# A change to a kernel

A Trainium2 kernel in raw Bass. Each change is traced through the code before it is run; then its result is given, and at the end why.

## The inputs

From the reference program:

~~~python
D_MODEL = 1024
BATCH = 1
SEQ = 512
DEPTH = 1
GRID_W = 64
CTX_LEN = 256
MIX_W = D_MODEL
NA_HEADS = 8
NA_HEAD_DIM = 64
NA_W = NA_HEADS * NA_HEAD_DIM
NA_KH = 8
NA_KW = 16
SGU_GROUPS = 8
SGU_W = MIX_W - NA_W
SGU_GROUP_DIM = SGU_W // SGU_GROUPS
SGU_CHUNK = 128
IN_COLS = 3 * NA_W + 2 * SGU_W
N_GROUPS = 4
EXPERTS_PER_GROUP = 4
N_EXPERTS = N_GROUPS * EXPERTS_PER_GROUP
TOP_K = 2
D_EXPERT = D_MODEL // 2
N_MOD = 6
EPS = 1e-6
DEPTH_2 = 2
D_MIX = D_MODEL
D_CONV = D_MIX // 4
D_LRU = D_MIX // 4
D_ATTN = D_MIX // 2
CONV_KERNEL = 31
LRU_HEADS = 4
LRU_HEAD_DIM = D_LRU // LRU_HEADS
LRU_CONV = 4
LRU_C = 8.0
HEAD_DIM = 64
N_Q_HEADS = D_ATTN // HEAD_DIM
N_KV_HEADS = 2
GQA_REP = N_Q_HEADS // N_KV_HEADS
KV_DIM = N_KV_HEADS * HEAD_DIM
WINDOW = 128
BLOCK = 128
REL_BUCKETS = 32
REL_MAX_DIST = 128
D_FF = 2816
ALPHA = (2.0 * DEPTH_2) ** 0.25
BETA = (8.0 * DEPTH_2) ** -0.25
LN_EPS = 1e-5
D_IN = 2 * D_CONV + 2 * D_LRU + D_ATTN + 2 * KV_DIM
def setup_inputs(seed=0):
    out = dict(first_inputs(seed))
    for name, value in second_inputs(seed + 1).items():
        if name != "x":
            out[name + "_2"] = value
    return out
def setup_inputs(seed=0):
    import zlib
    import numpy as np
    out = dict(_drawn_inputs(seed))
    spreads = {}
    factors = {'q_gain': 8.0,
     'k_gain': 8.0,
     'rpb': 8.0,
     'sgu_ln': 200.0,
     'sgu_b': 200.0,
     'out_gain': 16.587,
     'rg_b': 200.0,
     're_b': 200.0,
     'conv_dw_b_2': 8.0,
     'conv_ln_g_2': 3.138,
     'conv_ln_b_2': 8.0,
     'lru_conv_b_2': 3.857,
     'lru_ba_2': 64.0,
     'lru_bx_2': 31.638,
     'attn_sinks_2': 23.436,
     'rg_w': 2.889,
     're_w': 3.533,
     'w1': 2.746,
     'rel_bias_2': 2.782}
    for name, (base, spread) in spreads.items():
        noise = np.random.default_rng([zlib.crc32(name.encode()), seed]).standard_normal(out[name].shape)
        drawn = base * np.exp(spread * noise) if base else spread * noise
        out[name] = __import__('jax').numpy.asarray(drawn.astype(out[name].dtype))
    for name, factor in factors.items():
        out[name] = (out[name] * factor).astype(out[name].dtype)
    return out
~~~

## The kernel

This version passes the check below. Parts that the changes do not touch are left out, as marked.

~~~python
import concourse.bass as bass
from concourse import mybir
from contextlib import ExitStack
import numpy as np
import math
f32 = mybir.dt.float32
f32r = mybir.dt.float32r
ALU = mybir.AluOpType
ACT = mybir.ActivationFunctionType
AX = mybir.AxisListType
ds = bass.ds
P = 128
SEQ = 512
D = 1024
KC = D // P
TB = SEQ // P
HALF = 512
LAYERS = 2
D_FF = 2816
FC = D_FF // P
# ... lines 21 to 29 left out
CONV_K = 31
LRU_K = 4
LRU_C = 8.0
QH = 8
BAND = 2 * P
NEG = -1e30
REL_BUCKETS = 32
REL_MAX_DIST = 128
DIST = 3 * P
CTX = 256
CB_ = CTX // P
EPS = 1e-6
NCOL = 5
NB_ROWS = 8
GRID = 64
KW = 16
RP = 2 * GRID - 1
NDR = 15
WCOLS = 32
QCOLS = 16
WIN = NB_ROWS * WCOLS
W_FROM = [0, 8, 24, 32]
W_KIND = [0, 1, 1, 2]
GROUPS, EPG, EXPERTS = 4, 4, 16
D_EXP = 512
MAX_BLOCKS = 23
N_WIN = 4 * 7
ADA_WHOLE = KC // 2
N_FIRST = N_WIN + 8
class Tile:
    def __init__(self, at, pairs=0):
        self.at, self.pairs, self.slot = at, pairs, at % 2
    def plus(self, n):
        return self.at + n + 2 * self.pairs
    def loads(self):
        return 16 * (self.at // 2 + 1) + 16 * self.pairs
class DistanceRows:
    def __init__(self, nc, room, sem, A, PS):
        self.nc, self.A, self.PS = nc, A, PS
        self.rows = nc.dram_tensor("dist_rows", [QH, P, DIST], f32, kind="Internal").ap()
# ... lines 70 to 72 left out
        self.loaded, self.widened, self.product, self.ready, self.stored = [sem("dist_" + n) for n in ("loaded", "widened", "product", "ready", "stored")]
    def loads(self, sp):
        sp.dma_start(self.bucket_hot, self.A["bucket_hot"]).then_inc(self.loaded, 16)
        sp.dma_start(self.relb, self.A["rel_bias_2"]).then_inc(self.loaded, 16)
        sp.dma_start(self.mask, self.A["distance_mask"]).then_inc(self.loaded, 16)
# ... lines 78 to 94 left out
def shared(nc, ctx):
    S = Shared()
    sb = lambda n, shape, dt=f32: ctx.enter_context(nc.sbuf_tensor(n, shape, dt))
    sem = lambda n: ctx.enter_context(nc.semaphore(n))
    S.xtok = sb("xtok", [P, TB, D])
    S.xT_hi = sb("xT_hi", [P, KC, SEQ], f32r)
    S.xT_lo = sb("xT_lo", [P, KC, SEQ], f32r)
    S.raw = sb("w_raw", [P, 4, D])
    S.whi = sb("w_part_hi", [P, 2, D], f32r)
    S.wlo = sb("w_part_lo", [P, 2, D], f32r)
    S.ident = sb("identity", [P, P])
    S.PS = ctx.enter_context(nc.psum_tensor("PS", [P, 8, 512], f32))
    S.w_loaded = [sem("w_loaded0"), sem("w_loaded1")]
    S.w_hi, S.w_lo, S.w_used = sem("w_hi_ready"), sem("w_lo_ready"), sem("w_used")
    return S
def first_block(nc, ctx0, S, A, stop=None):
    xtok, xT_hi, xT_lo, raw, whi, wlo, ident, PS = S.xtok, S.xT_hi, S.xT_lo, S.raw, S.whi, S.wlo, S.ident, S.PS
    w_loaded, w_hi, w_lo, w_used = S.w_loaded, S.w_hi, S.w_lo, S.w_used
    ctx = ctx0.enter_context(ExitStack())
    own_sems = []
    def sem(n):
        own_sems.append(nc.alloc_semaphore(n))
        return own_sems[-1]
    def sb(c, n, shape, dt=f32):
        return c.enter_context(nc.sbuf_tensor(n, shape, dt))
# ... lines 120 to 123 left out
    def split_hi(t):
        nc.scalar.wait_ge(w_loaded[t.slot], t.loads())
        if t.plus(-1) > 0:
            nc.scalar.wait_ge(w_used, t.plus(-1))
        nc.scalar.activation(whi[:, t.slot, :], raw[:, t.slot, :], ACT.Copy).then_inc(w_hi, 1)
    def split_lo(t):
        nc.vector.wait_ge(w_hi, t.plus(1))
        nc.vector.tensor_tensor(wlo[:, t.slot, :], raw[:, t.slot, :], whi[:, t.slot, :].bitcast(f32), ALU.subtract).then_inc(w_lo, 1)
    def product(out, a, a_at, b, b_at, first, last):
        nc.tensor.matmul(out, a[0][a_at], b[0][b_at], start=first, stop=False)
        nc.tensor.matmul(out, a[0][a_at], b[1][b_at], start=False, stop=False)
        return nc.tensor.matmul(out, a[1][a_at], b[0][b_at], start=False, stop=last)
    W = (whi, wlo)
    XT = (xT_hi, xT_lo)
    ga_row = sb(ctx, "ga_row", [P, D])
    modT = sb(ctx, "modT", [P, 2, KC, 2])
    eps6 = sb(ctx, "eps6", [P, 1])
    ssum = sb(ctx, "sum_of_squares", [P, 8])
    tmp = sb(ctx, "evac_tmp1", [P, 2, SEQ])
    out_gT = sb(ctx, "out_gainT", [P, KC])
    v_rows = nc.dram_tensor("v_rows", [SEQ, HALF], f32, kind="Internal").ap()
    ys = nc.dram_tensor("expert_rows", [MAX_BLOCKS * P, D], f32, kind="Internal").ap()
    xs_rows = nc.dram_tensor("slot_rows", [(MAX_BLOCKS + 1) * P, D], f32, kind="Internal").ap()
    s_in, s_c, s_cb, s_scb = sem("x_loaded"), sem("c_loaded"), sem("c_silu"), sem("c_bcast")
    ADA_LOADS = ((0, 4), (4, 8), (8, 12), (12, 14), (14, 16))
    s_aw = [sem(f"ada_w{k}") for k in range(len(ADA_LOADS))]
    s_brow, s_x = sem("ada_bias_rows"), sem("x_in")
    s_cl, a_hi, a_lo, a_used = sem("c_parts"), sem("ada_hi"), sem("ada_lo"), sem("ada_used")
    s_rows, s_wide, s_out, s_xn = sem("ada_rows"), sem("ada_spread"), sem("ada_out"), sem("x_normed")
# ... lines 153 to 163 left out
    late_rows = nc.dram_tensor("late_rows", [4, D], f32, kind="Internal").ap()
# ... lines 165 to 174 left out
    with nc.Block() as block:
        @block.sync
        def _(sp):
            sp.dma_start(c2[:, :, :], A["cT"]).then_inc(s_c, 16)
            for i, (q0, q1) in enumerate(ADA_LOADS):
                if i == 1:
                    sp.dma_start(xtok[:, :, :], A["x"][0].rearrange("(b p) d -> p b d", p=P)).then_inc(s_x, 16)
                sec, k0 = q0 // KC, q0 % KC
                sp.dma_start(wada[:, q0:q1, :], A["w_ada"][0, k0 * P:(k0 + q1 - q0) * P, sec * D:(sec + 1) * D].rearrange("(k p) n -> p k n", p=P)).then_inc(s_aw[i], 16)
            for n in range(2):
                w_in_tile(sp, n)
            sp.dma_start(xn[:, TB:, :], A["ctx"][0].rearrange("(b p) d -> p b d", p=P)).then_inc(s_ctx, 16)
        @block.gpsimd
        def _(pool):
            nc.gpsimd.memset(sc4[:, :, 2:4], 0.0)
            nc.gpsimd.memset(eps6[:, :], EPS)
            pool.drain().then_inc(s_rps, 1)
# ... lines 192 to 228 left out
        def _(dve):
            V = nc.vector
            def section_out(n):
                dve.wait_ge(s_wide, n + 1)
                src = PS[:, rows_bank[n], 0:2 * KC].rearrange("p (c v) -> p c v", v=2)
# ... lines 234 to 284 left out
    ug = sb(keep, "u_gelu", [P, TB, HALF])
    vs = sb(keep, "vs_tok", [P, TB, HALF])
# ... lines 287 to 291 left out
    sqb = raw[:, 2:4, :].rearrange("p a n -> p (a n)").rearrange("p (b n) -> p b n", n=HALF)
# ... lines 293 to 301 left out
    HC = (hc_hi, hc_lo)
    def chunk(i):
        kc, of_ctx = i % KC, i // KC
        src = PS[:, 4 + kc // 2, kc % 2 * CTX:(kc % 2 + 1) * CTX] if of_ctx else PS[:, kc, :]
        parts = (hc_hi[:, kc, :], hc_lo[:, kc, :]) if of_ctx else (xT_hi[:, kc, :], xT_lo[:, kc, :])
        return src, modT[:, 0, kc, of_ctx:of_ctx + 1], modT[:, 1, kc, of_ctx:of_ctx + 1], parts, tmp[:, kc % 2, 0:src.shape[-1]]
    def modulate_act(act, i):
        src, b, s, (hi, _), full = chunk(i)
# ... lines 310 to 315 left out
        nc.scalar.activation(hi, src, ACT.Identity, bias=b, scale=s).then_inc(hi1, 1)
    def modulate_dve(dve, i):
        src, b, s, (hi, lo), full = chunk(i)
# ... lines 319 to 328 left out
    late = ((3, 0.0), (4, 1.0), (5, 0.0), (2, 0.0))
# ... lines 330 to 348 left out
    with nc.Block() as block:
# ... lines 350 to 389 left out
        def _(pe):
# ... lines 391 to 394 left out
            for n in range(N_WIN):
                g, kp = n // 4, n % 4
# ... lines 397 to 412 left out
                src, nb = (XT, TB) if g < NCOL else (HC, CB_)
# ... lines 414 to 474 left out
        def _(dve):
# ... lines 476 to 503 left out
            def vs_norm(step):
# ... lines 505 to 508 left out
                if step == 1:
# ... lines 510 to 512 left out
                    V.tensor_copy(ssum[:, 0:TB], sqb[:, 1, 0:2 * TB].rearrange("p (b v) -> p b v", v=2)[:, :, 1]).then_inc(lnv, 1)
# ... lines 514 to 523 left out
            def late_sum(p):
# ... lines 525 to 534 left out
                if kc == KC - 1:
                    dve.drain().then_inc(s_rows, 1)
            def late_row(n):
                s = LATE_TURN[n]
                dve.wait_ge(s_wide, 2 + s + 1)
                dve.wait_ge(s_brow, 32 + 16 * len(late))
                V.scalar_tensor_tensor(late_sums[s % 2][late_on(s), 0:D], PS[late_on(s), late_banks(n), :].rearrange("p a n -> p (a n)"), late[s][1], late_bias[late_on(s), :], ALU.add, ALU.add)
                dve.drain().then_inc(s_out, 1)
            for g in range(7):
                for kp in range(4):
# ... lines 545 to 560 left out
                    if g == 5:
                        dve.wait_ge(ev_a, kp + 1)
# ... lines 563 to 583 left out
    S.distance_rows = DistanceRows(nc, raw, sem, A, PS)
    PAIRS_ = 2 * 8
    prob = k_tok[:, 0:4, :].rearrange("p (s i) n -> p s i n", i=2)
    pT = sqb.rearrange("p (s i) (j q) -> p s i j q", i=2, q=P)
    ona = q_tok
# ... lines 589 to 591 left out
    MERGE_ROWS = [2, 3, 0, 1]
    s_vp = sem("v_windows_odd")
    def value_rows(queue, b):
        for j in range(2):
            src = bass.AP(v_rows.tensor, (4 * j * GRID + W_FROM[b]) * HALF, [[GRID * HALF, 4], [HALF, WCOLS], [1, HALF]])
            queue.dma_start(v_win[b][:, j * HALF:(j + 1) * HALF], src).then_inc((s_vw, s_vp)[b // 2], 16)
# ... lines 598 to 603 stand in the diff
            nc.gpsimd.memset(zero[:, :], 0.0).then_inc(s_own, 1)
            pool.drain()
            for c in range(4):
                pool.wait_ge(ev_a, 4 + c + 1)
                for p in range(2):
# ... lines 609 to 619 left out
            nc.gpsimd.memset(vs[:, 0:2, :], 0.0).then_inc(s_z, 1)
            pool.wait_ge(s_vp, 16 * 4)
        @block.sync
        def _(sp):
            S.distance_rows.loads(sp)
            for b in range(2):
                value_rows(sp, b)
            sp.dma_start(ga_row[:, :], late_rows[3, :].partition_broadcast(P)).then_inc(s_lst, 16)
            S.distance_rows.stores(sp)
            for n in range(2):
                w_out_tile(sp, n)
            sp.wait_ge(s_z, 1)
            sp.dma_start(ys[MIN_BLOCKS * P:, :].rearrange("(j p) d -> p j d", p=P),
                         vs[:, 0:2, :].rearrange("p a n -> p (a n)").unsqueeze(1).to_broadcast([P, MAX_BLOCKS - MIN_BLOCKS, D])).then_inc(s_zd, 16)
            sp.wait_ge(s_zd, 16)
            sp.wait_ge(s_lst, 80)
# ... lines 636 to 705 left out
        def _(act):
# ... lines 707 to 722 left out
            for u in range(PAIRS_):
# ... lines 724 to 728 left out
                nc.scalar.activation(pT[:, u % 2, 0, :, :].rearrange("p j q -> p (j q)"), PS[:, 4, :], ACT.Copy).then_inc(a_pt, 1)
# ... lines 730 to 732 left out
                if u == TB:
                    act.drain()
                    nc.scalar.activation(ssum[:, 0:TB], ssum[:, 0:TB], ACT.Sqrt, bias=eps6[:, 0:1], scale=1.0 / HALF).then_inc(sgr, 1)
        @block.vector
        def _(dve):
# ... lines 738 to 758 left out
            def finish(u):
                h = u // 2
                dve.wait_ge(a_o, u + 1)
                at = u % 2 * 2
                V.tensor_tensor(ona[:, at:at + 2, h * HD:(h + 1) * HD], PS[:, 6 + u % 2, 0:2 * P].rearrange("p (b d) -> p b d", d=P)[:, :, h % 2 * HD:(h % 2 + 1) * HD],
                                dn[:, u % 4, :].unsqueeze(2).to_broadcast([P, 2, HD]), ALU.mult).then_inc(a_oo, 1)
# ... lines 765 to 784 left out
            for u in range(PAIRS_):
# ... lines 786 to 792 left out
                if u == TB + 1:
                    dve.wait_ge(sgr, 1)
                    V.reciprocal(ssum[:, 0:TB], ssum[:, 0:TB])
                if TB + 2 <= u < 2 * TB + 2:
                    b = u - TB - 2
                    V.tensor_scalar(ug[:, b, :], ug[:, b, :], ssum[:, b:b + 1], None, ALU.mult)
            finish(PAIRS_ - 1)
# ... lines 800 to 930 stand in the diff
    keep.close()
    under.close()
    if stop == "attn":
        ctx.close()
        return
    moe = ExitStack()
    hf = sb(moe, "h_ffn", [P, TB, D])
# ... lines 938 to 943 left out
    late = sb(moe, "late_constants", [P, 32])
    RAW, PART, FIRST, NT = 12, 6, 8, 12
# ... lines 946 to 952 left out
    def load_up(sp, s, e, n):
        src = A["w1" if n < 4 else "w3"][0, e, n % 4 * 2 * P:(n % 4 + 1) * 2 * P, :].rearrange("a (p k) n -> p (a k) n", p=P)
        sp.dma_start(e_raw(s).rearrange("p (a n) -> p a n", n=D_EXP), src).then_inc(e_ld[s % RAW], 16)
    def load_down(sp, s, e, k):
        src = A["w2"][0, e, k * P:(k + 1) * P, :].rearrange("a (k p) n -> p (a k) n", p=P)
        sp.dma_start(e_raw(s).rearrange("p (a n) -> p a n", n=D), src).then_inc(e_ld[s % RAW], 16)
    xs_tok = sb(moe, "slot_tokens", [P, D])
# ... lines 960 to 965 left out
    e_hi, e_lo, e_used, e_sc, e_xs, e_xt, e_xh, e_xl, e_sl, e_hd, e_tr, e_hh, e_hl, e_y, e_st, e_all = [
        sem("ex_" + n) for n in ("hi", "lo", "used", "rows_scattered", "rows_loaded", "rows_tr", "rows_hi", "rows_lo", "silu", "hid", "tr",
                                 "hT_hi", "hT_lo", "y", "store", "all_stored")]
    e_half, e_half_hi, e_half_lo = [sem("ex_first_half_" + n) for n in ("tr", "hi", "lo")]
    class At:
        def __init__(self, j, n, back=0, turns=None):
# ... lines 972 to 978 left out
            self.loads = turns * 16 + 16 * (self.slot // RAW + 1)
    def tail(engine):
        near, last = [engine.value_load(plan[0:1, at:at + 1], min_val=EXPERTS - 2, max_val=MAX_BLOCKS) for at in (26, 25)]
        return lambda n: At(None, n, turns=near), lambda n: At(None, n, turns=last), last
    def wait_lo(engine, t):
        engine.wait_ge(e_lo, t.done)
    def expert_lo(t):
        nc.vector.wait_ge(e_hi, t.done)
        nc.vector.tensor_tensor(e_wlo(t.slot), e_raw(t.slot), e_whi(t.slot).bitcast(f32), ALU.subtract).then_inc(e_lo, 1)
# ... lines 988 to 993 stand in the diff
    hfT = sb(rt, "hfT", [P, KC, SEQ])
    hf_hi, hf_lo = sb(rt, "h_ffn_hi", [P, TB, D], f32r), sb(rt, "h_ffn_lo", [P, TB, D], f32r)
    in_first = sb(rt, "first_slots_hot", [P, TB, P], f32r)
    rw = sb(rt, "router_w", [P, KC, 20])
    rbT = sb(rt, "router_b", [20, 1])
    lower = sb(rt, "before", [P, P])
# ... lines 1000 to 1002 left out
    lgT = sb(rt, "logitsT", [20, SEQ])
    SETS = TB * (1 + GROUPS)
    r80 = sb(rt, "r80", [P, 6, SETS, 4])
    top = sb(rt, "set_tops", [P, 4, SETS])
# ... lines 1007 to 1010 left out
    jk = sb(rt, "slot_constants", [P, 2, 16])
    over = sb(rt, "over", [P, 16, 3])
    jmore = sb(rt, "block_constants", [P, 2, 24])
    bj = sb(rt, "by_block", [P, 24, 16])
    bjf = sb(rt, "by_block_sum", [P, 32])
# ... lines 1016 to 1026 stand in the diff
        sp.wait_ge(q_n, TB)
        for n in range(FIRST - 2, FIRST):
# ... lines 1029 to 1034 stand in the diff
        pool.drain().then_inc(q_x, 1)
        pool.wait_ge(q_slots, 1)
# ... lines 1037 to 1054 stand in the diff
        nc.scalar.activation(r1[:, 2, :], r1[:, 1, :], ACT.Exp).then_inc(q_e2, 1)
        nc.scalar.activation(r80[:, 5, 0:TB, :], r80[:, 4, 0:TB, :], ACT.Exp).then_inc(q_e2, 1)
        for n in range(3, PART):
            expert_hi(n)
        for h in range(2):
# ... lines 1060 to 1080 stand in the diff
        nc.tensor.matmul(PS[:, 4, 0:TB * 16], ones[:, :], masks, start=True, stop=True)
        nc.tensor.matmul(PS[:, 5, 0:TB * 16], lower[:, :], masks, start=True, stop=True).then_inc(q_rk, 1)
        pe.wait_ge(q_hh, TB)
        pe.wait_ge(q_slots, 2)
        def chosen(hot, bank, h):
            for b in range(TB):
                for part in (hf_hi, hf_lo):
                    last = nc.tensor.matmul(PS[:, bank + h, :], hot[:, b, :], part[:, b, h * HALF:(h + 1) * HALF], start=b == 0 and part is hf_hi, stop=b == TB - 1 and part is hf_lo)
            return last
# ... lines 1090 to 1113 stand in the diff
        TS(jmore[:, 0, :], jrow[:, 0:24], -float(EXPERTS), None, ALU.add)
        STT(jmore[:, 1, :], jrow[:, 0:24], float(EXPERTS), jrow[:, 0:24], ALU.is_lt, ALU.mult)
        for b in range(TB):
            dve.wait_ge(q_hh, b + 1)
            TT(hf_lo[:, b, :], hf[:, b, :], hf_hi[:, b, :].bitcast(f32), ALU.subtract)
        four = lambda a: a.unsqueeze(2).to_broadcast([P, SETS, 4])
        lg, hot_1, hot_2, work = [r80[:, k, :, :] for k in range(4)]
        top_1, top_2, gap, which = [top[:, k, :] for k in range(4)]
        def first_max(src, best, hot):
            V.tensor_reduce(best, src, AX.X, ALU.max)
            dr()
            TT(work, src, four(best), ALU.is_equal)
            dr()
            TT(work, work, first4[:, :].unsqueeze(1).to_broadcast([P, SETS, 4]), ALU.mult)
            dr()
            V.tensor_reduce(which, work, AX.X, ALU.max)
            dr()
            TT(hot, work, four(which), ALU.is_equal)
# ... lines 1132 to 1138 stand in the diff
        V.tensor_copy(r16[:, 3, :, :].rearrange("p b (g e) -> p b g e", e=4), hot_g.unsqueeze(3).to_broadcast([P, TB, 4, 4]))
        STT(r80[:, 4, :, :], hot_1, NEG, lg, ALU.mult, ALU.add)
        dr()
        first_max(r80[:, 4, :, :], top_2, hot_2)
        for k, hot in ((0, hot_1), (1, hot_2)):
            TT(r16[:, k, :, :], of_group(hot)[:, :, 4:20], r16[:, 3, :, :], ALU.mult)
        TT(gap, top_2, top_1, ALU.subtract)
        dr()
        TT(r16[:, 2, :, :], r16[:, 0, :, :], r16[:, 1, :, :], ALU.add)
        dr().then_inc(q_m, 1)
        by_set = lambda t: t.rearrange("p (b s) -> p b s", b=TB)
        TT(r80[:, 5, 0:TB, :], by_set(gap)[:, :, 1:5], hot_g, ALU.mult)
        TT(r80[:, 4, 0:TB, :], of_group(lg)[:, :, 0:4], by_set(top_1)[:, :, 0:1].to_broadcast([P, TB, 4]), ALU.subtract).then_inc(q_e1, 1)
# ... lines 1152 to 1155 left out
        earlier = r16[:, 4, :, :]
# ... lines 1157 to 1187 left out
        TT(in_first[:, :, :], jrow[:, :].unsqueeze(1).to_broadcast([P, TB, P]), r1[:, 0, :].unsqueeze(2).to_broadcast([P, TB, P]), ALU.is_equal).then_inc(q_slots, 1)
# ... lines 1189 to 1202 left out
        for at, more in ((24, 0), (25, 1), (26, 2)):
# ... lines 1204 to 1224 left out
        TT(gates[:, 1, :], gates[:, 0, :], r1[:, 2, :], ALU.mult).then_inc(q_gates, 1)
        dve.wait_ge(q_in, 2)
        TT(in_first[:, :, :], jrow[:, :].unsqueeze(1).to_broadcast([P, TB, P]), late[:, 24:28].unsqueeze(2).to_broadcast([P, TB, P]), ALU.is_equal).then_inc(q_in2, 1)
# ... lines 1228 to 1244 left out
    def experts_sp(sp, first_tile):
        router_sp(sp)
        def rows(j):
            sp.dma_start(xs_tok[:, :], xs_rows[ds(j * P, P), :]).then_inc(e_xs, 16)
        for n in range(RAW - FIRST, FIRST):
            wait_lo(sp, At(0, n - RAW + FIRST))
# ... lines 1251 to 1302 left out
    def experts_pe(pe):
        router_pe(pe)
        def rows_T(n, more):
            rows = yb if isinstance(n, int) and n == 2 else xs_tok
# ... lines 1307 to 1377 left out
    def experts_act(act):
# ... lines 1379 to 1382 left out
        def hi(t):
# ... lines 1384 to 1387 left out
        def rows_hi(n):
            act.wait_ge(e_xt, n)
            nc.scalar.activation(xs_hi[:, :, :].rearrange("p k n -> p (k n)"), PS[:, 0:2, :].rearrange("p a n -> p (a n)"), ACT.Copy).then_inc(e_xh, 1)
# ... lines 1391 to 1408 left out
        def turn(j, first):
            hi(At(j, 0))
            hi(At(j, 1))
            if first:
                silu(1, At(0, 3))
                for n in range(2, 5):
                    hi(At(j, n))
            act.wait_ge(e_used, At(j, 7, 1).done)
            rows_hi(j + 1)
            for n in range(5 if first else 2, 7):
                hi(At(j, n))
            hidden_hi(j)
            for n in range(7, 10):
                hi(At(j, n))
            if not first:
                send(j - 1)
            silu(j + 1, At(j, 3))
            hi(At(j, 10))
            hi(At(j, 11))
# ... lines 1428 to 1437 left out
    def experts_dve(dve):
        router_dve(dve)
        V = nc.vector
        lo = expert_lo
# ... lines 1442 to 1468 left out
        def turn(j, first):
            for n in range(5 if first else 2):
                lo(At(j, n))
            hidden(j, At(j, 7, 1))
            rows_lo(j + 1)
            for n in range(5 if first else 2, 7):
                lo(At(j, n))
            hidden_lo(j)
            if not first:
                rows_out(j - 1, At(j, 11, 1).done)
            for n in range(7, 12):
                lo(At(j, n))
# ... lines 1481 to 1491 left out
    S.ys, S.slot_i, S.gates, S.g_last, S.gf_row = ys, late_slot_i, gates, late[:, 4:8], gf_row
    S.e_used, S.in_lastT, S.in_lastT_ready, S.last_rows, S.gates_set = e_used, in_lastT, l_hotT, (sl, hid), q_gates
    S.experts_sp, S.experts_pool, S.experts_pe, S.experts_act, S.experts_dve = experts_sp, experts_pool, experts_pe, experts_act, experts_dve
# ... lines 1495 to 1499 left out
    S.finish_first = finish
# ... lines 1501 to 1507 left out
CUT = SEQ // 2
class Part:
    def __init__(self, n, hi, lo, used, free, first=0, turns=0):
        self.n, self.hi, self.lo = n, hi, lo
        self.made = n + 1 + 4 * turns
        self.room = n - 3 + 4 * turns
        self.loads = 16 * (n // 4 + 1) + 16 * turns
        self.used, self.first = used + 4 * turns, first
        self.free = free + 4 * turns if free else None
def second_block(nc, ctx, S, A, out):
    xtok, xT_hi, xT_lo, ident, PS = S.xtok, S.xT_hi, S.xT_lo, S.ident, S.PS
    whi, wlo = S.whi, S.wlo
    def sem(n):
        return ctx.enter_context(nc.semaphore(n))
    def sb(c, n, shape, dt=f32):
        return c.enter_context(nc.sbuf_tensor(n, shape, dt))
    flat = lambda t: t.rearrange("p a n -> p (a n)")
    raw = [S.raw[:, k, :] for k in range(4)]
    w_loaded = [sem(f"w2_loaded{k}") for k in range(4)]
    w_hi, w_lo, w_used = sem("w2_hi_ready"), sem("w2_lo_ready"), sem("w2_used")
# ... lines 1528 to 1531 left out
    def split_hi(t):
        nc.scalar.wait_ge(w_loaded[t.n % 4], t.loads)
        if t.free is not None:
            nc.scalar.wait_ge(w_used, t.free)
        nc.scalar.activation(t.hi, raw[t.n % 4], ACT.Copy).then_inc(w_hi, 1)
    def split_lo(t):
        nc.vector.wait_ge(w_hi, t.made)
        nc.vector.tensor_tensor(t.lo, raw[t.n % 4], t.hi.bitcast(f32), ALU.subtract).then_inc(w_lo, 1)
    def product(out, a, a_at, b, b_at, first, last):
        nc.tensor.matmul(out, a[0][a_at], b[0][b_at], start=first, stop=False, skip_group_check=True)
        nc.tensor.matmul(out, a[0][a_at], b[1][b_at], start=False, stop=False, skip_group_check=True)
        return nc.tensor.matmul(out, a[1][a_at], b[0][b_at], start=False, stop=last, skip_group_check=True)
    XT = (xT_hi, xT_lo)
# ... lines 1545 to 1547 left out
    FIRST = [0, 66, 88, 154, 220, 242]
# ... lines 1549 to 1556 left out
    def ffn_tile(s, k, h=None, tail=None, turns=0):
# ... lines 1558 to 1560 left out
        if k < 2 * UP_HEAD:
            at = FC - 12 + 2 * (k - 2)
# ... lines 1563 to 1590 left out
    def down_src(l, j, n):
        half, kp = n // (FC // 2), n % (FC // 2)
# ... lines 1593 to 1597 left out
    MOUT_ORDER = [2, 3, 0, 1]
    def mout_src(l, n):
        half, kp = n // 4, MOUT_ORDER[n % 4]
# ... lines 1601 to 1621 left out
    def sums(b, h):
        at = xtok[:, b, h * HALF:(h + 1) * HALF]
# ... lines 1624 to 1639 left out
    def ln_finish_dve(dve, s, half, rows_done=None):
        at = slice(2 * half, 2 * half + 2)
# ... lines 1642 to 1655 left out
    def transposes(pe, s, half):
        if s:
            pe.wait_ge(ln_done, 2 * (s - 1) + half + 1)
        else:
            pe.wait_ge(rows_in, 2 * half + 2)
        for kc in (0, 4, 1, 5, 2, 6, 3, 7):
            for i in range(2):
                last = nc.tensor.transpose(turned(half, kc)[0][:, i * P:(i + 1) * P], xtok[:, 2 * half + i, kc * P:(kc + 1) * P], ident[:, :])
            last.then_inc(tr_done, 1)
    def turn_act(act, s, half, kc):
        src, cols = turned(half, kc)
# ... lines 1667 to 1672 left out
        src, cols = turned(half, kc)
# ... lines 1674 to 1721 left out
                def _(pool):
                    if s == 0:
                        S.experts_pool(pool)
                        for b in range(TB):
                            for k in range(2):
                                nc.gpsimd.indirect_dma_start(out=y_rows[2 * b + k], out_offset=None, in_=S.ys[:, :], in_offset=bass.IndirectOffsetOnAxis(ap=S.slot_i[:, k * TB + b:k * TB + b + 1], axis=0)).then_inc(y_in[b], 16)
                        nc.gpsimd.memset(eps[:, :], LN_EPS)
                        nc.gpsimd.memset(ones_ch[:, :], 1.0 / 256.0)
                        pool.drain().then_inc(consts_set, 1)
# ... lines 1731 to 2032 left out
                def _(sp):
                    sp.dma_start(small[:, :, 0:42], A["mix_small_2"][l]).then_inc(m["small_loaded"], 16)
                    sp.dma_start(sink_l[:, :], A["attn_sinks_2"][l, :].partition_broadcast(P)).then_inc(m["small_loaded"], 16)
                    for n in (4, 5):
                        load_tile(sp, T(n), mix_src(l, n))
                    sp.dma_start(bias_tab[:, :, :], S.distance_rows.table()).then_inc(m["table_in"], 16)
                    sp.wait_ge(m["pads_set"], l + 1)
                    for ch in range(2):
                        for hh in range(2):
                            for dst, src in ((gate_a, "lru_wa_2"), (gate_x, "lru_wx_2")):
                                sp.dma_start(dst[hh * HD:(hh + 1) * HD, ch, hh * HD:(hh + 1) * HD], A[src][l, 2 * ch + hh]).then_inc(m["gates_loaded"], 16)
                    for n in range(6, N_MIN):
                        load_tile(sp, T(n), mix_src(l, n))
                    norm_rows(sp, s)
                @block.gpsimd
                def _(pool):
                    nc.gpsimd.memset(glu[:, :, 0:CONV_K - 1], 0.0)
                    nc.gpsimd.memset(gate_a[:, :, :], 0.0)
                    nc.gpsimd.memset(gate_x[:, :, :], 0.0)
                    nc.gpsimd.memset(xb[:, :, 0:LRU_K - 1], 0.0)
                    pool.drain()
                    for p in range(2):
                        nc.gpsimd.memset(k_lo[own[1 - p], p, :].bitcast(f32), 0.0)
                    pool.drain().then_inc(m["pads_set"], 1)
# ... lines 2057 to 2276 left out
                def _(sp):
                    for n in range(4):
                        load_tile(sp, Unplaced(TO(0).n + n), mout_src(l, n))
                @block.gpsimd
                def _(pool):
                    nc.gpsimd.tensor_tensor(xc[:, :, :], xc[:, :, :], i_g[:, :, :], ALU.mult).then_inc(m["gated_in"], 1)
# ... lines 2283 to 2429 left out
                def _(sp):
                    for n in range(4, N_MOUT):
                        load_tile(sp, TO(n), mout_src(l, n))
                    ahead.load(sp)
# ... lines 2434 to 2526 left out
    at = np.arange(3 * P)
# ... lines 2528 to 2553 left out
    rows = np.full((8, NDR, RP + 1), NEG, np.float32)
    rows[:, :, GRID - KW:GRID + KW - 1] = g("rpb")[0]
    qr, qc, kr, kc = np.ogrid[0:NB_ROWS, 0:QCOLS, 0:NB_ROWS, 0:WCOLS]
# ... lines 2557 to 2559 left out
        at = np.where((col >= start) & (col < start + KW), GRID - 1 + col - QCOLS * b - qc, RP)
# ... lines 2561 to 2571 left out
    rows = [g("conv_dw_w_2")] + [g(n)[:, None] for n in ("conv_dw_b_2", "conv_ln_g_2", "conv_ln_b_2")] + [g("lru_conv_w_2")] + [
        g(n)[:, None] for n in ("lru_conv_b_2", "lru_ba_2", "lru_bx_2", "lru_lambda_2")]
# ... lines 2574 to 2576 left out
def build(nc, A, out):
    with ExitStack() as ctx:
        S = shared(nc, ctx)
# ... lines 2580 to 2592 left out
~~~

## The check

Each version is built for the chip and then run in the instruction-level simulator with its race detector on. The run must end, and the outputs must be finite and agree with the reference within bounds. A version can fail by a data race, a semaphore race, a deadlock, NaN or inf, wrong values, a read of memory that it has not written, or a refusal by the build. The simulator fills memory that was never written with NaN and refuses most reads of bytes that still belong to an earlier tile.

## Change 1, to the kernel above

~~~diff
--- before.py
+++ after.py
@@ -598,6 +598,10 @@
     def w_out_tile(sp, n):
         half, kp = n // 4, MERGE_ROWS[n % 4]
         load_tile(sp, Tile(N_WIN + n), A["w_out"][0, kp * 2 * P:(kp + 1) * 2 * P, half * HALF:(half + 1) * HALF].rearrange("(k p) n -> p k n", p=P))
+    spent = [s_c, s_cb, s_scb, s_brow, s_x, s_cl, a_hi, a_lo, a_used, s_wide, s_out]
+    nc.clear_and_free_semaphores(spent)
+    for old in spent:
+        own_sems.remove(old)
     with nc.Block() as block:
         @block.gpsimd
         def _(pool):
@@ -800,131 +804,173 @@
     s_sr, tr5, hi5, rd5 = [sem("mrg_" + n) for n in ("root", "tr", "hi", "ready")]
     s_late_in = sem("late_rows_loaded")
     s_n, s_rows, s_sum = sem("mrg_norm"), sem("mrg_rows_out"), sem("mrg_rows_summed")
+    ROW_ORDER = [(0, 0), (1, 0), (0, 1), (2, 0), (1, 1), (3, 0), (2, 1), (3, 1)]
     MERGE_ORDER = [4, 5, 6, 7, 0, 1, 2, 3]
     s_z2, s_xsz = sem("zeros_set_again"), sem("slots_cleared")
-    spent = [s_c, s_cb, s_scb, s_brow, s_x, s_cl, a_hi, a_lo, a_used, s_wide, s_out]
-    nc.clear_and_free_semaphores(spent)
-    for old in spent:
-        own_sems.remove(old)
-    with nc.Block() as block:
-        @block.gpsimd
-        def _(pool):
-            nc.gpsimd.memset(sqb[:, 0:2, :], 0.0).then_inc(s_z2, 1)
-            pool.wait_ge(s_z2, 1)
-            pool.dma_start(xs_rows.rearrange("(j p) d -> p j d", p=P),
-                           sqb[:, 0:2, :].rearrange("p a n -> p (a n)").unsqueeze(1).to_broadcast([P, MAX_BLOCKS + 1, D])).then_inc(s_xsz, 16)
-            pool.wait_ge(s_xsz, 16)
-        @block.sync
-        def _(sp):
-            for n in range(2, 8):
-                w_out_tile(sp, n)
-            for k, row in enumerate((1, 0)):
-                sp.wait_ge(w_lo, N_WIN + 7 + k)
-                sp.dma_start(raw[:, k, :], late_rows[row, :].partition_broadcast(P)).then_inc(s_late_in, 16)
-            sp.wait_ge(s_late_in, 32)
-        @block.scalar
-        def _(act):
-            def turn(i):
-                kc = MERGE_ORDER[i]
-                act.wait_ge(tr5, i + 1)
-                if i % 2 == 0:
-                    if i:
-                        act.wait_ge(rd5, i - 1)
-                    nc.scalar.activation(tmp[:, 0, :], PS[:, 4 + i % 4, :], ACT.Copy, scale=out_gT[:, kc:kc + 1])
-                nc.scalar.activation(xT_hi[:, kc, :], PS[:, 4 + i % 4, :], ACT.Copy, scale=out_gT[:, kc:kc + 1]).then_inc(hi5, 1)
-            split_hi(Tile(N_WIN))
-            turn(0)
-            turn(1)
-            split_hi(Tile(N_WIN + 1))
-            turn(2)
-            turn(3)
+    def merge_pool(pool):
+        nc.gpsimd.memset(sqb[:, 0:2, :], 0.0).then_inc(s_z2, 1)
+        pool.wait_ge(s_z2, 1)
+        pool.dma_start(xs_rows.rearrange("(j p) d -> p j d", p=P),
+                       sqb[:, 0:2, :].rearrange("p a n -> p (a n)").unsqueeze(1).to_broadcast([P, MAX_BLOCKS + 1, D])).then_inc(s_xsz, 16)
+        pool.wait_ge(s_xsz, 16)
+    def merge_sp(sp):
+        for n in range(2, 8):
+            w_out_tile(sp, n)
+        for k, row in enumerate((1, 0)):
+            sp.wait_ge(w_lo, N_WIN + 7 + k)
+            sp.dma_start(raw[:, k, :], late_rows[row, :].partition_broadcast(P)).then_inc(s_late_in, 16)
+    def merge_act(act):
+        def turn(i):
+            kc = MERGE_ORDER[i]
+            act.wait_ge(tr5, i + 1)
+            if i % 2 == 0:
+                if i:
+                    act.wait_ge(rd5, i - 1)
+                nc.scalar.activation(tmp[:, 0, :], PS[:, 4 + i % 4, :], ACT.Copy, scale=out_gT[:, kc:kc + 1])
+            nc.scalar.activation(xT_hi[:, kc, :], PS[:, 4 + i % 4, :], ACT.Copy, scale=out_gT[:, kc:kc + 1]).then_inc(hi5, 1)
+        split_hi(Tile(N_WIN))
+        turn(0)
+        turn(1)
+        split_hi(Tile(N_WIN + 1))
+        turn(2)
+        turn(3)
+        for b in range(TB):
+            nc.scalar.activation(vs[:, b, :], ona[:, b, :], ACT.Square, accum_out=ssum[:, b:b + 1])
+        act.drain()
+        nc.scalar.activation(ssum[:, 0:TB], ssum[:, 0:TB], ACT.Sqrt, bias=eps6[:, 0:1], scale=1.0 / HALF).then_inc(s_sr, 1)
+        split_hi(Tile(N_WIN + 2))
+        for i in range(4, KC):
+            turn(i)
+        def tail_hi(n):
+            t = Tile(N_WIN + n)
+            act.wait_ge(w_loaded[t.slot], t.loads())
+            if n >= 6:
+                act.wait_ge(w_used, N_WIN + n - 3)
+            nc.scalar.activation(out_hi[:, n - 4, :] if n < 6 else whi[:, t.slot, :], raw[:, t.slot, :], ACT.Copy).then_inc(w_hi, 1)
+        def square(b, half, summed):
+            at = b + TB * half
+            act.wait_ge(s_sum, summed)
+            nc.scalar.activation(xs_tok[:, 0:HALF], xtok[:, b, half * HALF:(half + 1) * HALF], ACT.Square, accum_out=ssum[:, at:at + 1])
+            act.drain()
+            if half:
+                nc.scalar.activation(ssum[:, at:at + 1], ssum[:, at:at + 1], ACT.Sqrt, bias=late[:, 28 + b:29 + b], scale=1.0 / D).then_inc(s_root, 1)
+            else:
+                nc.scalar.activation(late[:, 28 + b:29 + b], ssum[:, at:at + 1], ACT.Identity, bias=eps6[:, 0:1], scale=1.0 / D)
+            act.drain()
+        split_hi(Tile(N_WIN + 3))
+        for n in range(4, 8):
+            tail_hi(n)
+        for k, (b, half) in enumerate(ROW_ORDER):
+            square(b, half, k + 1)
+    def merge_dve(dve):
+        V = nc.vector
+        def turned_v(b):
+            dve.wait_ge(q_tr, b + 1)
+            V.tensor_copy(hfT[:, KC // 2:, b * P:(b + 1) * P], PS[:, 2 * (b % 2) + 1, :].rearrange("p (k n) -> p k n", n=P)).then_inc(q_ev_v, 1)
+        def turn(i):
+            kc = MERGE_ORDER[i]
+            dve.wait_ge(hi5, i + 1)
+            if i % 2 == 1:
+                dve.drain()
+                V.tensor_scalar(tmp[:, 1, :], PS[:, 4 + i % 4, :], out_gT[:, kc:kc + 1], None, ALU.mult)
+                dve.drain()
+            V.tensor_tensor(xT_lo[:, kc, :], tmp[:, i % 2, :], xT_hi[:, kc, :].bitcast(f32), ALU.subtract).then_inc(rd5, 1)
+        split_lo(Tile(N_WIN))
+        turn(0)
+        turn(1)
+        split_lo(Tile(N_WIN + 1))
+        turn(2)
+        turn(3)
+        dve.wait_ge(s_sr, 1)
+        V.reciprocal(ssum[:, 0:TB], ssum[:, 0:TB])
+        dve.drain()
+        for b in range(TB):
+            V.tensor_scalar(ona[:, b, :], ona[:, b, :], ssum[:, b:b + 1], None, ALU.mult)
+        dve.drain().then_inc(s_n, 1)
+        split_lo(Tile(N_WIN + 2))
+        for i in range(4, KC):
+            turn(i)
+        def residual(b, half):
+            x = xtok[:, b, half * HALF:(half + 1) * HALF]
+            V.tensor_tensor(tmp[:, b % 2, :], PS[:, 4 * half + b, :], ga_row[:, half * HALF:(half + 1) * HALF], ALU.mult)
+            dve.drain()
+            V.tensor_tensor(x, x, tmp[:, b % 2, :], ALU.add).then_inc(s_sum, 1)
+            dve.drain()
+        def tail_lo(n):
+            t = Tile(N_WIN + n)
+            hi, lo = (out_hi[:, n - 4, :], out_lo[:, n - 4, :]) if n < 6 else (whi[:, t.slot, :], wlo[:, t.slot, :])
+            dve.wait_ge(w_hi, t.plus(1))
+            V.tensor_tensor(lo, raw[:, t.slot, :], hi.bitcast(f32), ALU.subtract).then_inc(w_lo, 1)
+        def rows(b):
+            at = TB + b
+            dve.wait_ge(s_root, b + 1)
+            V.reciprocal(ssum[:, at:at + 1], ssum[:, at:at + 1])
+            dve.drain()
+            V.scalar_tensor_tensor(hf[:, b, :], xtok[:, b, :], ssum[:, at:at + 1], scf_row, ALU.mult, ALU.mult)
+            dve.drain()
+            V.tensor_tensor(hf[:, b, :], hf[:, b, :], shf_row, ALU.add).then_inc(q_n, 1)
+        split_lo(Tile(N_WIN + 3))
+        for n in range(4, 7):
+            tail_lo(n)
+        dve.wait_ge(w_used, N_WIN + 4)
+        residual(0, 0)
+        tail_lo(7)
+        residual(1, 0)
+        dve.wait_ge(s_rows, 1)
+        residual(0, 1)
+        residual(2, 0)
+        dve.wait_ge(s_late_in, 32)
+        rows(0)
+        dve.wait_ge(s_rows, 2)
+        residual(1, 1)
+        residual(3, 0)
+        rows(1)
+        dve.wait_ge(s_rows, 3)
+        residual(2, 1)
+        rows(2)
+        dve.wait_ge(s_rows, 4)
+        residual(3, 1)
+        turned_v(0)
+        turned_v(1)
+        rows(3)
+        turned_v(2)
+        turned_v(3)
+    def merge_pe(pe):
+        def transposes(i):
+            kc = MERGE_ORDER[i]
+            src = ug if kc >= 4 else ona
             for b in range(TB):
-                nc.scalar.activation(vs[:, b, :], ona[:, b, :], ACT.Square, accum_out=ssum[:, b:b + 1])
-            act.drain()
-            nc.scalar.activation(ssum[:, 0:TB], ssum[:, 0:TB], ACT.Sqrt, bias=eps6[:, 0:1], scale=1.0 / HALF).then_inc(s_sr, 1)
-            split_hi(Tile(N_WIN + 2))
-            for i in range(4, KC):
-                turn(i)
-            for n in range(3, 8):
-                split_hi(Tile(N_WIN + n))
+                to = PS[:, 4 + i % 4, b * P:(b + 1) * P] if kc >= 4 else PS[:, 4 + i % 4, :].rearrange("p (r b c) -> p b r c", b=TB, r=NB_ROWS)[:, b]
+                last = nc.tensor.transpose(to, src[:, b, (kc % 4) * P:(kc % 4 + 1) * P], ident[:, :])
+            last.then_inc(tr5, 1)
+        for i in range(4):
+            transposes(i)
+        for n in range(4):
+            kp = MERGE_ROWS[n]
+            t = Tile(N_WIN + n)
+            pe.wait_ge(rd5, 2 * n + 2)
+            pe.wait_ge(w_lo, t.plus(1))
             for b in range(TB):
-                act.wait_ge(s_sum, b + 1)
-                nc.scalar.activation((vs, ug)[b // 2][:, 2 * (b % 2):2 * (b % 2) + 2, :].rearrange("p a n -> p (a n)"), xtok[:, b, :], ACT.Square, accum_out=ssum[:, b:b + 1])
-            act.drain()
-            nc.scalar.activation(ssum[:, 0:TB], ssum[:, 0:TB], ACT.Sqrt, bias=eps6[:, 0:1], scale=1.0 / D)
-        @block.vector
-        def _(dve):
-            V = nc.vector
-            def turn(i):
-                kc = MERGE_ORDER[i]
-                dve.wait_ge(hi5, i + 1)
-                if i % 2 == 1:
-                    dve.drain()
-                    V.tensor_scalar(tmp[:, 1, :], PS[:, 4 + i % 4, :], out_gT[:, kc:kc + 1], None, ALU.mult)
-                    dve.drain()
-                V.tensor_tensor(xT_lo[:, kc, :], tmp[:, i % 2, :], xT_hi[:, kc, :].bitcast(f32), ALU.subtract).then_inc(rd5, 1)
-            split_lo(Tile(N_WIN))
-            turn(0)
-            turn(1)
-            split_lo(Tile(N_WIN + 1))
-            turn(2)
-            turn(3)
-            dve.wait_ge(s_sr, 1)
-            V.reciprocal(ssum[:, 0:TB], ssum[:, 0:TB])
-            dve.drain()
-            for b in range(TB):
-                V.tensor_scalar(ona[:, b, :], ona[:, b, :], ssum[:, b:b + 1], None, ALU.mult)
-            dve.drain().then_inc(s_n, 1)
-            split_lo(Tile(N_WIN + 2))
-            for i in range(4, KC):
-                turn(i)
-            def residual(b, half):
-                x = xtok[:, b, half * HALF:(half + 1) * HALF]
-                V.tensor_tensor(tmp[:, b % 2, :], PS[:, 4 * half + b, :], ga_row[:, half * HALF:(half + 1) * HALF], ALU.mult)
-                dve.drain()
-                last = V.tensor_tensor(x, x, tmp[:, b % 2, :], ALU.add)
-                if half:
-                    last.then_inc(s_sum, 1)
-                dve.drain()
-            for n in range(3, 8):
-                split_lo(Tile(N_WIN + n))
-                if n == 5:
-                    dve.wait_ge(w_used, N_WIN + 4)
-                    for b in range(TB):
-                        residual(b, 0)
-            for b in range(TB):
-                dve.wait_ge(s_rows, b + 1)
-                residual(b, 1)
-        @block.tensor
-        def _(pe):
-            def transposes(i):
-                kc = MERGE_ORDER[i]
-                src = ug if kc >= 4 else ona
-                for b in range(TB):
-                    to = PS[:, 4 + i % 4, b * P:(b + 1) * P] if kc >= 4 else PS[:, 4 + i % 4, :].rearrange("p (r b c) -> p b r c", b=TB, r=NB_ROWS)[:, b]
-                    last = nc.tensor.transpose(to, src[:, b, (kc % 4) * P:(kc % 4 + 1) * P], ident[:, :])
-                last.then_inc(tr5, 1)
-            for i in range(4):
-                transposes(i)
-            for n in range(8):
-                half, kp = n // 4, MERGE_ROWS[n % 4]
+                for kk in range(2):
+                    kc = 2 * kp + kk
+                    last = product(PS[:, b, :], XT, (slice(None), kc, slice(b * P, (b + 1) * P)), W, (slice(None), t.slot, slice(kk * HALF, (kk + 1) * HALF)), n == 0 and kk == 0, n == 3 and kk == 1)
+            last.then_inc(w_used, 1)
+            if n == 0:
+                pe.wait_ge(s_n, 1)
+                for i in range(4, KC):
+                    pe.wait_ge(rd5, i - 3)
+                    transposes(i)
+        for b in range(TB):
+            for n in range(4, 8):
+                kp = MERGE_ROWS[n - 4]
                 t = Tile(N_WIN + n)
-                if half == 0:
-                    pe.wait_ge(rd5, 2 * n + 2)
-                pe.wait_ge(w_lo, t.plus(1))
-                for b in range(TB):
-                    for kk in range(2):
-                        kc = 2 * kp + kk
-                        last = product(PS[:, 4 * half + b, :], XT, (slice(None), kc, slice(b * P, (b + 1) * P)), W, (slice(None), t.slot, slice(kk * HALF, (kk + 1) * HALF)), n % 4 == 0 and kk == 0, n % 4 == 3 and kk == 1)
-                    if n == 7:
-                        last.then_inc(s_rows, 1)
-                if n < 7:
-                    last.then_inc(w_used, 1)
-                if n == 0:
-                    pe.wait_ge(s_n, 1)
-                    for i in range(4, KC):
-                        pe.wait_ge(rd5, i - 3)
-                        transposes(i)
+                parts, at = ((out_hi, out_lo), n - 4) if n < 6 else (W, t.slot)
+                if b == 0:
+                    pe.wait_ge(w_lo, t.plus(1))
+                for kk in range(2):
+                    kc = 2 * kp + kk
+                    last = product(PS[:, 4 + b, :], XT, (slice(None), kc, slice(b * P, (b + 1) * P)), parts, (slice(None), at, slice(kk * HALF, (kk + 1) * HALF)), n == 4 and kk == 0, n == 7 and kk == 1)
+            last.then_inc(s_rows, 1)
     att.close()
     proj.close()
     table.close()
@@ -988,6 +1034,10 @@
     def scatter(i):
         k, b = i // TB, i % TB
         nc.gpsimd.indirect_dma_start(out=xs_rows[:, :], out_offset=bass.IndirectOffsetOnAxis(ap=slot_i[:, k, b:b + 1], axis=0), in_=hf[:, b, :], in_offset=None).then_inc(e_sc, 16)
+    tail_parts = ExitStack()
+    out_hi, out_lo = [sb(tail_parts, f"out_parts_{n}", [P, 2, D], f32r) for n in ("hi", "lo")]
+    tail_parts.close()
+    s_root = sem("row_root")
     rt = ExitStack()
     shf_row, scf_row = raw[:, 1, :], raw[:, 0, :]
     gf_loaded = sem("gf_row_loaded")
@@ -1016,11 +1066,15 @@
     q_ld, q_n, q_tr, q_ev, q_ev_v, q_lgT, q_lgT_out, q_lg, q_e1, q_e2, q_m, q_rk, q_x, q_hh, q_slots, q_in, q_xs, q_plan, q_gates, q_in2, q_xs2 = [sem("rt_" + n) for n in (
         "loaded", "norm", "tr", "evac", "evac_v", "logitsT", "logitsT_out", "logits", "exp_in", "exp_out", "mask", "rank", "ones_set", "rows_hi", "slots", "first_hot", "first_rows", "plan_set", "gates_set", "second_hot", "second_rows")]
     def router_sp(sp):
+        merge_sp(sp)
         for d, n in ((rw[:, :, :], "router_w"), (lower[:, :], "before"), (first4[:, :], "first4"), (jrow[:, :], "jrow")):
             sp.dma_start(d, A[n]).then_inc(q_ld, 16)
         sp.dma_start(rbT[0:4, :], A["rg_b"][0].unsqueeze(1)).then_inc(q_ld, 16)
         sp.dma_start(rbT[4:20, :], A["re_b"][0].rearrange("g e -> (g e)").unsqueeze(1)).then_inc(q_ld, 16)
-        for n in range(FIRST - 2):
+        for n in range(FIRST - 4):
+            load_up(sp, n, slice(0, 1), n)
+        sp.wait_ge(s_xsz, 16)
+        for n in range(FIRST - 4, FIRST - 2):
             load_up(sp, n, slice(0, 1), n)
         for n in range(RAW - FIRST):
             load_up(sp, FIRST + n, slice(1, 2), n)
@@ -1029,6 +1083,7 @@
             load_up(sp, n, slice(0, 1), n)
         sp.dma_start(gf_row[:, :], late_rows[2, :].partition_broadcast(P)).then_inc(gf_loaded, 16)
     def router_pool(pool):
+        merge_pool(pool)
         nc.gpsimd.memset(ones[:, :], 1.0)
         nc.gpsimd.memset(unit16[:, :], 1.0)
         nc.gpsimd.memset(r16[:, 4, 0, :], 0.0)
@@ -1037,18 +1092,22 @@
         for i in range(5):
             scatter(i)
     def router_act(act):
+        merge_act(act)
         def expert_hi(n):
             t = At(0, n)
             act.wait_ge(e_ld[t.slot % RAW], t.loads)
             nc.scalar.activation(e_whi(t.slot), e_raw(t.slot), ACT.Copy).then_inc(e_hi, 1)
-        for kc in range(0, KC, 2):
-            act.wait_ge(q_tr, kc + 1)
-            nc.scalar.activation(hfT[:, kc, :], PS[:, kc, :], ACT.Copy).then_inc(q_ev, 1)
+        def turned_a(b):
+            act.wait_ge(q_tr, b + 1)
+            nc.scalar.activation(hfT[:, 0:KC // 2, b * P:(b + 1) * P], PS[:, 2 * (b % 2), :].rearrange("p (k n) -> p k n", n=P), ACT.Copy).then_inc(q_ev, 1)
+        def rows_hi(b):
+            nc.scalar.activation(hf_hi[:, b, :], hf[:, b, :], ACT.Copy).then_inc(q_hh, 1)
         for b in range(TB):
-            act.wait_ge(q_n, b + 1)
-            nc.scalar.activation(hf_hi[:, b, :], hf[:, b, :], ACT.Copy).then_inc(q_hh, 1)
-        act.wait_ge(q_lgT, 1)
-        nc.scalar.activation(lgT[:, :], PS[0:20, 0, :], ACT.Identity, bias=rbT[:, 0:1]).then_inc(q_lgT_out, 1)
+            turned_a(b)
+            rows_hi(b)
+        for at, n in ((slice(0, 3 * P), 3), (slice(3 * P, SEQ), 4)):
+            act.wait_ge(q_lgT, n)
+            nc.scalar.activation(lgT[:, at], PS[0:20, 4 if n == 3 else 6, at], ACT.Identity, bias=rbT[:, 0:1]).then_inc(q_lgT_out, 1)
         for n in range(3):
             expert_hi(n)
         act.wait_ge(q_e1, 2)
@@ -1060,21 +1119,34 @@
             act.wait_ge(q_in, h + 1)
             nc.scalar.activation(xs_tok[:, h * HALF:(h + 1) * HALF], PS[:, 6 + h, :], ACT.Copy).then_inc(q_xs, 1)
     def router_pe(pe):
-        for b in range(TB):
+        merge_pe(pe)
+        def turned_rows(b):
             pe.wait_ge(q_n, b + 1)
             for kc in range(KC):
-                last = nc.tensor.transpose(PS[:, kc, b * P:(b + 1) * P], hf[:, b, kc * P:(kc + 1) * P], ident[:, :])
-                if b == TB - 1:
-                    last.then_inc(q_tr, 1)
+                last = nc.tensor.transpose(PS[:, 2 * (b % 2) + kc // 4, kc % 4 * P:(kc % 4 + 1) * P], hf[:, b, kc * P:(kc + 1) * P], ident[:, :])
+            last.then_inc(q_tr, 1)
+        def logits(b):
+            pe.wait_ge(q_ev, b + 1)
+            pe.wait_ge(q_ev_v, b + 1)
+            for kc in range(KC):
+                last = nc.tensor.matmul(PS[0:20, 4 if b < 3 else 6, b * P:(b + 1) * P], rw[:, kc, :], hfT[:, kc, b * P:(b + 1) * P], start=kc == 0, stop=kc == KC - 1, skip_group_check=True)
+            last.then_inc(q_lgT, 1)
+        def tokens_first(b):
+            return nc.tensor.transpose(PS[:, 5, b * 20:(b + 1) * 20], lgT[:, b * P:(b + 1) * P], ident[0:20, 0:20])
+        turned_rows(0)
+        turned_rows(1)
         pe.wait_ge(q_ld, 96)
-        for kc in range(KC):
-            pe.wait_ge(q_ev_v if kc % 2 else q_ev, kc // 2 + 1)
-            last = nc.tensor.matmul(PS[0:20, 0, :], rw[:, kc, :], hfT[:, kc, :], start=kc == 0, stop=kc == KC - 1)
-        last.then_inc(q_lgT, 1)
+        logits(0)
+        turned_rows(2)
+        logits(1)
+        turned_rows(3)
+        logits(2)
+        logits(3)
         pe.wait_ge(q_lgT_out, 1)
-        for b in range(TB):
-            last = nc.tensor.transpose(PS[:, 1, b * 20:(b + 1) * 20], lgT[:, b * P:(b + 1) * P], ident[0:20, 0:20])
-        last.then_inc(q_lg, 1)
+        for b in range(3):
+            tokens_first(b)
+        pe.wait_ge(q_lgT_out, 2)
+        tokens_first(3).then_inc(q_lg, 1)
         pe.wait_ge(q_x, 1)
         pe.wait_ge(q_m, 1)
         masks = r16[:, 2, :, :].rearrange("p b n -> p (b n)")
@@ -1090,24 +1162,10 @@
         for h in range(2):
             chosen(in_first, 6, h).then_inc(q_in, 1)
     def router_dve(dve):
+        merge_dve(dve)
         V = nc.vector
         TT, TS, STT = V.tensor_tensor, V.tensor_scalar, V.scalar_tensor_tensor
         dr = dve.drain
-        V.reciprocal(ssum[:, 0:TB], ssum[:, 0:TB])
-        dr()
-        def scaled(b):
-            STT(hf[:, b, :], xtok[:, b, :], ssum[:, b:b + 1], scf_row, ALU.mult, ALU.mult)
-        def shifted(b):
-            TT(hf[:, b, :], hf[:, b, :], shf_row, ALU.add).then_inc(q_n, 1)
-        scaled(0)
-        for b in range(TB):
-            dr()
-            if b + 1 < TB:
-                scaled(b + 1)
-            shifted(b)
-        for kc in range(1, KC, 2):
-            dve.wait_ge(q_tr, kc + 1)
-            V.tensor_copy(hfT[:, kc, :], PS[:, kc, :]).then_inc(q_ev_v, 1)
         dve.wait_ge(q_ld, 96)
         TS(jk[:, 0, :], jrow[:, 0:16], float(P), None, ALU.mult)
         TS(jk[:, 1, :], jrow[:, 0:16], -float(P), float(P * (EXPERTS - 1)), ALU.mult, ALU.add)
@@ -1132,7 +1190,7 @@
             dr()
         of_group = lambda t: t.rearrange("p (b s) e -> p b (s e)", b=TB)
         dve.wait_ge(q_lg, 1)
-        V.tensor_copy(lg.rearrange("p s e -> p (s e)"), PS[:, 1, 0:SETS * 4])
+        V.tensor_copy(lg.rearrange("p s e -> p (s e)"), PS[:, 5, 0:SETS * 4])
         dr()
         first_max(lg, top_1, hot_1)
         hot_g = of_group(hot_1)[:, :, 0:4]
~~~

### Trace

1. Hunks in order.
- Eleven old semaphores (`s_c` … `s_out`) are cleared and freed before the attention block instead of after it.
- The merge block becomes `merge_pool/sp/act/dve/pe`. Tiles 4 and 5 go to `out_hi/out_lo`, and the residual order changes to `ROW_ORDER`. Squares go to `xs_tok`, statistics to `ssum[:, 0:8]` and `late[:, 28:32]`, and the rows of `hf` are made there.
- `out_hi/out_lo` are allocated and closed just ahead of `rt`; `s_root` is new.
- `router_sp` calls the merge and adds `s_xsz >= 16` before loads 4 and 5; `router_pool` calls the merge.
- `router_act/pe/dve` use banks 0-3 for transposes, 4 and 6 for logits, and 5 for the token-first logits.

2. Is a cleared semaphore still needed? `s_x`, `s_c` and the `a_*` names belong to the modulation stage. `s_wide`, `s_brow` and `s_out` appear in `late_row`, inside the projection block. The printed attention lines use `s_lst`, `s_z`, `s_vp`, `ev_a`, `a_pt`, `a_o`, `a_oo` and `sgr`, none of them on the list. The clear stays between blocks, as before. Part of the attention block is left out; nothing printed uses a cleared name.

3. Tile counts, `N_WIN` = 28. PE raises `w_used` once each for tiles 0..3, giving 32.
- `split_hi` of tile 3 waits for 30: tile 1 has left slot 1.
- `tail_hi(4)` and `tail_hi(5)` write new buffers and need no slot.
- `tail_hi(6)` waits for 31: tile 2 has left slot 0. `tail_hi(7)` waits for 32: tile 3 has left slot 1.
- DVE waits `w_hi >= t.plus(1)`, 33 to 36, then raises `w_lo` to match. PE waits for 33..36 only at `b == 0`, and later `b` follow in its queue.
The final `w_used` is 32 where it was 35. The second block has its own `w2_used`, and no printed later wait uses the old one.

4. Cycle check. DVE does lo of 3, 4, 5, 6, then `wait_ge(w_used, 32)`. PE reaches 32 with `w_lo` 32 and `rd5` 8, both earlier in DVE's queue. `tail_lo(7)` then needs `w_hi` 36, which needs `w_used` 32. SP's late rows need `w_lo` 35 and 36; `rows(0)` waits `s_late_in >= 32` after `tail_lo(7)`. No cycle.

5. Do sums match squares? DVE residuals run (0,0), (1,0), (0,1), (2,0), (1,1), (3,0), (2,1), (3,1), the same as `ROW_ORDER`, with square k waiting for k+1. Half 0 leaves `sum0/D + eps` in `late[:, 28+b]`, and `act.drain()` follows. Half 1 takes it as bias: sqrt(sum1/D + sum0/D + eps), the full norm. `s_root` rises for b = 0, 1, 2, 3, matching `rows(b)`. Half 0 reuses `ssum[:, 0:4]` only after `s_sum`, behind DVE's use of the previous statistics. Half 1 uses columns 4..7.

6. Bytes of `out_hi/out_lo`: 2*1024*4 = 8192 each, 16384 together. `hfT` is 8*512*4 = 16384 and is the first allocation of `rt`, so it takes these bytes. Can `hfT` be written before PE finishes the parts? `turned_a(0)` waits `q_tr >= 1`, which PE raises after all merge matmuls; the Trainium skill's TensorE page states that matmuls complete in program order. `turned_v(0)` also follows `s_rows` 4. Closed.

7. Old buffers under the new ones: `ug`, `ona` and `vs` may share bytes with `hf`, `xs_tok`, `late`, the parts and expert slots, since the barrier is gone.
- `tail_hi(4)` follows ACT's `turn(7)`, which waited `tr5` 8: all transposes of `ug` and `ona` are done, and the `vs` squares were drained.
- `square` and `rows` follow `w_used` 32.
- SP's new loads follow `w_lo` 36, itself behind `w_used` 32.

8. Pool is different: after `s_xsz` it runs `memset(ones)`, `unit16` and `r16`, with no wait on the merge. Could those bytes be `ug` or `ona`? They lie in `rt`, behind `hfT` (16 KiB), `hf_hi/hf_lo` (32 KiB) and `in_first`, and behind all of `moe` (`hf` 16 KiB, `xs_tok` and more), so roughly 70 KiB or more above where `moe` starts. `ug` and `vs` are the first printed buffers of `keep`. Full addresses are left out; the distance makes overlap unlikely. This stays the residual risk.

9. Zero source: `sqb` is `raw[:, 2:4]`; Pool clears the bytes of `raw[:, 2, :]` and the DMA reads them. SP adds `wait_ge(s_xsz, 16)` before loads 4 and 5. Loads 6 and 7 still wait `q_n` 4, when `raw` 0 and 1, the scale and shift rows, have been read. That fits slots 4..7 being `raw`; the mapping itself is left out.

10. PSUM.
- Merge output 4+b is written by PE while DVE reads, of these banks, only those whose `s_rows` was raised. Bank 4's transposes are gone by `rd5` 8.
- `turned_rows(0)`, banks 0 and 1, waits `q_n` 1, after residuals (0,0) and (1,0).
- `turned_rows(1)`, banks 2 and 3, waits `q_n` 2, after (2,0) and (3,0).
- Rows 2 reuse 0 and 1 behind `logits(0)`, which waited `q_ev` and `q_ev_v` 1. Rows 3 reuse 2 and 3 behind `logits(1)`.
- ACT reads bank 4 at `q_lgT` 3 while PE writes bank 6. Token rows go to bank 5, last read by residual (1,1) before `q_n` 3.
- Masks rewrite 4 and 5 after `q_lgT_out` 2 and `q_m`.
Logits b = 0..2 share bank 4 with a start each, but each group ends before the next. By the Trainium skill's PSUM page a start clears bits, not data, so earlier columns survive.

11. Router waits. DVE `turned_v(1)` needs `q_tr` 2, from `q_n` 2, already raised. `rows(3)` needs `s_root` 4, after residual (3,1). `turned_v(2)` needs `logits(0)`, which needs `turned_a(0)`, behind square (3,1). ACT then alternates to `q_tr` 4, PE raises `q_lgT` to 4, and ACT answers with 2. `rows_hi(b)` reads `hf` behind `q_tr` b+1. No cycle.

12. Names bound after the merge functions are defined (`hfT`, `scf_row`, `s_root`, `late`) are bound before the calls; `late` is by then the SBUF tensor.

13. Forecast: no fault is found in the printed lines. The riskiest new access is the reuse of the `out_hi/out_lo` bytes by `hfT`, closed by `act.wait_ge(q_tr, b + 1)` and DVE's `s_rows` 4. The remaining doubt is Pool's early memsets, which would be a data race if addresses met. A pass is expected.

Verdict before the run: it passes the check (chance of passing: 77 in 100).

### Result

The version passed the check. It also gave the right result on a Trainium2 chip.

## Why change 1 passed

A near version failed with a data race:

~~~text
PsumBankConflict: PSUM bank conflict (core 0): Activation READ(PS) and the earlier PE WRITE(PS) both use PSUM bank 4, partitions 0-31, and nothing orders them: the earlier instruction is PE instruction #1425 and engine Activation is only synchronized with PE instructions through #1417.
Prior Instruction I-4836 :  PE Matmult out=[dt.float32@PS_set+2432:[[4096, 20], [1, 128]]] in=[dt.float32@hfT_set+3968:[[4096, 128], [1, 128]], dt.float32@router_w_set+140:[[160, 128], [1, 20]]] start_tensor_calc=False stop_tensor_calc=True tile_size=(128, 32) tile_position=(0, 0)  update:S[rt_logitsT]++1
[cut]
~~~

From that version to this one:

~~~diff
--- before.py
+++ after.py
@@ -1108,5 +1108,5 @@
         for at, n in ((slice(0, 3 * P), 3), (slice(3 * P, SEQ), 4)):
             act.wait_ge(q_lgT, n)
-            nc.scalar.activation(lgT[:, at], PS[0:20, 4, at], ACT.Identity, bias=rbT[:, 0:1]).then_inc(q_lgT_out, 1)
+            nc.scalar.activation(lgT[:, at], PS[0:20, 4 if n == 3 else 6, at], ACT.Identity, bias=rbT[:, 0:1]).then_inc(q_lgT_out, 1)
         for n in range(3):
             expert_hi(n)
@@ -1130,5 +1130,5 @@
             pe.wait_ge(q_ev_v, b + 1)
             for kc in range(KC):
-                last = nc.tensor.matmul(PS[0:20, 4, b * P:(b + 1) * P], rw[:, kc, :], hfT[:, kc, b * P:(b + 1) * P], start=kc == 0, stop=kc == KC - 1, skip_group_check=True)
+                last = nc.tensor.matmul(PS[0:20, 4 if b < 3 else 6, b * P:(b + 1) * P], rw[:, kc, :], hfT[:, kc, b * P:(b + 1) * P], start=kc == 0, stop=kc == KC - 1, skip_group_check=True)
             last.then_inc(q_lgT, 1)
         def tokens_first(b):
~~~

The easiest place to break is where ACT copies logits out while PE still computes the last token block. ACT waits `q_lgT` 3, but PE goes straight from `logits(2)` to `logits(3)` with no wait on ACT's read. The near version put all four blocks in bank 4. Its message shows PE #1425 writing `PS_set+2432`, which is 4*512 + 384, the columns of b = 3. ACT was ordered only through #1417, eight matmuls (KC) earlier, at the end of `logits(2)`. The reading ACT instruction is likely the first copy, of columns 0 to 383. The columns were disjoint, but the bank was the same. The message states this rule, and the Trainium skill's PSUM page agrees: two engines must be kept apart per bank and quadrant, whatever the columns.

Here `PS[0:20, 4 if b < 3 else 6, ...]` sends b = 3 to bank 6, and ACT reads bank 6 only at `q_lgT` 4. Bank 6 is free by then: `residual(2, 1)` precedes `rows(2)`, and `logits(3)` follows `turned_rows(3)`, which waits `q_n` 4. PE's bank 5 transposes of the first three blocks wait `q_lgT_out` 1, and the masks return to bank 4 only after `q_lgT_out` 2.

The trace in hindsight. Step 10 decided it: "ACT reads bank 4 at `q_lgT` 3 while PE writes bank 6" is exactly the overlap that the near version got wrong. Step 13 named the reuse of the `out_hi/out_lo` bytes by `hfT` as the riskiest access instead; that reuse is closed as step 6 says. The counts hold on recount: `w_used` 32 against 35 before, `w_lo` 33 to 36, eight residuals against eight squares, and 16384 bytes for `hfT`. Steps 2, 8 and 9 rested partly on left-out lines: the rest of the attention block, the addresses under Pool's memsets, and the slot map. The simulator pass, with its race detector on, reported no fault at any of the three.

To carry over. When a copy out of PSUM is made to start before the producer's last group, check that the group still being written lies in another bank (or quadrant) than the one being read; disjoint columns are not enough.
